# A change to a kernel

A Trainium2 kernel in raw Bass. Each change is traced through the code before it is run; then its result is given, and at the end why.

## The inputs

From the reference program:

~~~python
D_MODEL = 1024
BATCH = 1
SEQ = 256
DEPTH = 1
DEC_BATCH = 8
DEC_SEQ = 4
PAST_LEN = 1024
PAGE_SIZE = 128
ATTN_WIDTH = D_MODEL // 2
SSM_WIDTH = D_MODEL - ATTN_WIDTH
HEAD_DIM = 64
N_HEADS = ATTN_WIDTH // HEAD_DIM
DILATED_GROUPS = ((128, 1), (512, 4), (2048, 16))
MAX_WINDOW = max(w for w, _ in DILATED_GROUPS)
SSM_GROUP = 16
N_SSM_GROUPS = SSM_WIDTH // SSM_GROUP
SSM_STATE = 64
MIX_IN = 3 * ATTN_WIDTH + SSM_WIDTH
N_EXPERTS = 32
TOP_K = 4
D_FF = D_MODEL
SWIGLU_LIMIT = 7.0
SWIGLU_ALPHA = 1.702
MOE_BLOCK = 128
RMS_EPS = 1e-5
NEG_INF = -1e30
kernel_name = "hymba_dilated_s5_moe_step"
~~~

The reference program's inputs, by name, type and shape:

~~~text
x_prompt: float32 [1, 256, 1024]
x_sample: float32 [8, 4, 1024]
cache_k: float32 [1, 8, 1024, 8, 64]
cache_v: float32 [1, 8, 1024, 8, 64]
state_ssm_re: float32 [1, 8, 32, 64]
state_ssm_im: float32 [1, 8, 32, 64]
norm_mix_g: float32 [1, 1024]
w_in: float32 [1, 1024, 2048]
attn_out_norm_g: float32 [1, 512]
ssm_a_re: float32 [1, 32, 64]
ssm_a_im: float32 [1, 32, 64]
ssm_log_dt: float32 [1, 32]
ssm_b_re: float32 [1, 32, 64, 16]
ssm_b_im: float32 [1, 32, 64, 16]
ssm_c_re: float32 [1, 32, 16, 64]
ssm_c_im: float32 [1, 32, 16, 64]
ssm_d: float32 [1, 32, 16]
w_glu: float32 [1, 512, 512]
b_glu: float32 [1, 512]
ssm_out_norm_g: float32 [1, 512]
w_out: float32 [1, 1024, 1024]
norm_ffn_g: float32 [1, 1024]
w_router: float32 [1, 1024, 32]
b_router: float32 [1, 32]
w_moe1: float32 [1, 32, 1024, 2048]
b_moe1: float32 [1, 32, 2048]
w_moe2: float32 [1, 32, 1024, 1024]
b_moe2: float32 [1, 32, 1024]
norm_final_g: float32 [1024]
~~~

## The kernel

This version passes the check below. Parts that the changes do not touch are left out, as marked.

~~~python
from contextlib import ExitStack
import numpy as np
import concourse.bass as bass
from concourse import mybir
F32 = mybir.dt.float32
I32 = mybir.dt.int32
U32 = mybir.dt.uint32
ALU = mybir.AluOpType
ACT = mybir.ActivationFunctionType
AX = mybir.AxisListType.X
P = 128
D = 1024
J = D // P
SEQ, NB, NSEQ = 256, 8, 4
NS = NB * NSEQ
NTOK = SEQ + NS
TILES = [(0, P), (P, P), (SEQ, NS)]
# ... lines 18 to 21 left out
NEXP, TOPK, DFF = 32, 4, 1024
CAP = 32
NQ = D // (P // CAP)
CHUNKS = -(-NTOK // CAP)
# ... lines 26 to 37 left out
NPIECE = 12
NSLOT = 20
TURNS = 5
C_ID, C_GM, C_TRI, C_BP, C_BS, C_IOTA, C_QM = 0, 128, 256, 384, 768, 1600, 1984
C_STACK = 2048
C_TIE, C_PLACE, C_COL = 2080, 2112, 2144
# ... lines 44 to 64 left out
        at = C_BS + 512 + 160 * half
        c[:, at:at + P] = window_bias(qpos - (16 * (r % 32) + r // 32)[None, :])
        s = np.arange(NS)[None, :]
        same = (half * 4 + p // 8 % 4) == s // NSEQ
# ... lines 69 to 80 left out
def places():
    spread = sorted(range(NEXP - FIXED), key=lambda i: int(format(i + 1, "05b")[::-1], 2))
    rank = list(range(NEXP))
# ... lines 84 to 86 left out
def decoder_step(nc, I, O):
    with ExitStack() as ctx:
# ... lines 89 to 108 left out
        ident = con[:, C_ID:C_ID + P]
        tri = con[:, C_TRI:C_TRI + P]
        iota = con[:, C_IOTA:C_IOTA + 384]
        gmask = con[:, C_GM:C_GM + P]
        qmask = con[:, C_QM:C_QM + NB * 8].rearrange("p (b k) -> p b k", b=NB)
        stack = con[:, C_STACK:C_STACK + NEXP]
# ... lines 115 to 123 left out
        at = [3072]
# ... lines 125 to 127 left out
        sel = moe_buf(3 * CAP).rearrange("p (t s) -> p t s", t=3)
        selg = moe_buf(3 * P).rearrange("p (t q s) -> p t q s", t=3, s=CAP)
        pick = moe_buf(CAP)
        xs = moe_buf(NQ)
        xe = moe_buf(NQ).rearrange("p (m c) -> p m c", c=P)
# ... lines 133 to 138 left out
        posm = moe_buf(NEXP * 3).rearrange("p (e t) -> p e t", e=NEXP)
        gate = moe_buf(NEXP * 3).rearrange("p (e t) -> p e t", e=NEXP)
# ... lines 141 to 154 left out
        g_last = kvr_flat[:, 2048:2048 + D]
# ... lines 156 to 186 left out
        ssm_p = mixer[:, 4 * NTOK:4 * NTOK + 1024].rearrange("p (m i r t) -> p m i r t", m=2, i=2, r=2)
# ... lines 188 to 197 left out
        ones = sb("ones", [P, P])
# ... lines 199 to 201 left out
        sums = uni[:, 5760:6336].rearrange("p (a t) -> p a t", a=2)
        lgT = uni[:, 4608:4608 + NTOK]
        kvb = kvg.rearrange("p (b t) -> p b t", b=4)
        st = sb("st", [P, 96])
        gT = sb("gT", [3 * NEXP, P])
        rt_s = routing[:, 0:576].rearrange("p (t k e) -> p t k e", t=3, k=6)
        top = low_buf(3 * 32).rearrange("p (t k) -> p t k", t=3)
        tidx = sb("tidx", [P, 3, 8], U32)
        oh = routing[:, 576:960].rearrange("p (t k e) -> p t k e", t=3, k=TOPK)
        cnt = sb("cnt", [P, NEXP], I32)
        blk_n = sb("blk_n", [P, NEXP], I32)
        nblk = sb("nblk", [P, 2, NEXP])
        names_o = sb("names_o", [P, NEXP], I32)
        put = oh[0:NEXP, 0, :, :]
        rank = st[0:NEXP, 80:84]
        tie_row, place_row = con[0:NEXP, C_TIE:C_TIE + NEXP], con[0:NEXP, C_PLACE:C_PLACE + NEXP]
        tie_col, name_col = con[0:NEXP, C_COL:C_COL + 1], con[0:NEXP, C_COL + 1:C_COL + 2]
        ps = ctx.enter_context(nc.psum_tensor("ps", [P, 8, 512], F32))
        names = """x con prm win0 win1 wglu wout late gff kload0 kload1 vload0 vload1 vload2 vload3 out ss ms
# ... lines 221 to 223 left out
            wo_ps x2 ss3 ms3 rt3 hs3 h hT_ps lg rout gates posps cntr gT_ps gT chain_v chain_p
            gex ysv b2 etab_p etab_v gmx con_rest sc osel o_ev yfin
            sel selg pick gath xs xeT_ps xe hid glin sgm swc midr selT_ps selT mt_ps mt out_ps y comb
            w_used init blks dec""".split()
        S = {n: sem("s_" + n) for n in names}
        s_w = [sem(f"s_w{k}") for k in range(NSLOT)]
        NPRM = 11
        def bc(ap, shape):
            return ap.broadcast_to(shape)
# ... lines 233 to 236 left out
        def angles(pair, r):
            return bc(e_tab[:, r, 2 * pair:2 * pair + 2, :].unsqueeze(2), [P, 2, 2, HALF])
# ... lines 239 to 241 left out
        def slot(turn, k):
            return slots[(NPIECE * turn + k) % NSLOT]
        def landed(turn, k):
            return s_w[(NPIECE * turn + k) % NSLOT]
        def loads(turn, k):
            return 16 * ((NPIECE * turn + k) // NSLOT + 1)
        def piece(e, k):
            if k < 8:
                src = I["w_moe1"][0, bass.ds(e, 1), :, :].rearrange("a (q c m) (g n) -> (a c) q m g n", q=4, m=2, g=2)
                return src[:, k // 2, k % 2]
            src = I["w_moe2"][0, bass.ds(e, 1), :, :].rearrange("a (q c m) n -> (a c) q m n", q=4, m=2)
# ... lines 253 to 259 stand in the diff
                count = eng.value_load(cnt[0:1, bass.ds(e, 1)], min_val=1, max_val=NTOK)
                name = expert_at(eng, e) if named else None
                with eng.Fori(0, 2 * CAP, CAP) as p:
                    with eng.If(count > p):
                        with eng.Fori(p, 2 * p + CAP, CAP) as o:
                            with eng.If(count > 2 * o - p):
                                with eng.Fori(2 * o - p, 6 * o - 4 * p + CAP, CAP) as c:
                                    with eng.If(count > c):
                                        n = eng.snap(done, min_val=0, max_val=NEXP * CHUNKS)
                                        first = nc.s_assert_within(c, 0, CHUNKS * CAP - CAP, skip_runtime_bounds_check_because="p, o, c of the three loops give 0; 1, 2; 3 to 8 times CAP")
                                        block_of(n, turn, name, before, first)
                                        eng.reg_add(done, done, 1)
# ... lines 272 to 277 stand in the diff
        @block.sync
        def _(sp):
            sp.dma_start(x[:, 0:2, :], I["x_prompt"][0].rearrange("(t p) d -> p t d", p=P)).then_inc(S["x"], 16)
            sp.dma_start(x[0:NS, 2, :], I["x_sample"].rearrange("b t d -> (b t) d")).then_inc(S["x"], 16)
            sp.dma_start(con[:, 0:2 * P], I["con"][:, 0:2 * P]).then_inc(S["con"], 16)
            def small(dst, src):
                sp.dma_start(dst, src).then_inc(S["prm"], 16)
            def late(dst, src):
                sp.dma_start(dst, src).then_inc(S["late"], 16)
            wv = I["w_in"][0].rearrange("(p j) (g n) -> p g j n", j=J, g=4)
            with nc.allow_non_contiguous_dma(reason="parameters of a few hundred words"):
# ... lines 289 to 304 left out
                late(bro[:, :], I["b_router"].broadcast_to([P, NEXP]))
# ... lines 306 to 341 left out
            for a, nm in enumerate("kv"):
                sp.dma_start(O[nm + "_p"].rearrange("a b (t p) h e -> p (a b t) (h e)", p=P), kv_rows[:, a, 0:2, :]).then_inc(S["out"], 16)
                sp.dma_start(O[nm + "_s"].rearrange("a b t h e -> (a b t) (h e)"), kv_rows[0:NS, a, 2, :]).then_inc(S["out"], 16)
# ... lines 345 to 350 left out
            sp.dma_start(g_row, I["norm_ffn_g"].broadcast_to([P, D])).then_inc(S["gff"], 16)
            def fill(n):
                turn, k = divmod(n, NPIECE)
                sp.dma_start(slots[n], piece(turn, k)).then_inc(landed(turn, k), 16)
# ... lines 355 to 358 left out
            for t in range(3):
                sp.dma_start(b2_rows[NEXP * t:NEXP * t + NEXP, :], I["b_moe2"][0]).then_inc(S["b2"], 16)
            sp.wait_ge(S["osel"], 1)
            fill(9)
            fill(10)
            sp.wait_ge(S["glu_ps"], 4)
            fill(11)
            sp.wait_ge(S["wo_ps"], 3)
            for q in range(4):
                sp.dma_start(b1_rows[32 * q:32 * q + 32, :].rearrange("p (g n) -> p g n", g=2),
                             I["b_moe1"][0].rearrange("e (g q n) -> e q g n", g=2, q=4)[:, q]).then_inc(S["b2"], 16)
            for n in range(12, 18):
                fill(n)
            sp.wait_ge(S["lgT"], 1)
# ... lines 373 to 381 stand in the diff
                if k < NPIECE - 1:
                    sp.wait_ge(S["w_used"], ahead * (NPIECE - 1) + (k + 1))
                else:
                    sp.wait_ge(S["out_ps"], ahead + 1)
                later, k2 = divmod(k + NSLOT, NPIECE)
                sp.dma_start(slot(turn, k), piece(following[later - 1], k2)).then_inc(landed(turn, k), 16)
            whole, rest = divmod(NEXP * NPIECE - NSLOT, NPIECE)
            def blocks_ahead(e):
                return sp.value_load(blk_n[0:1, bass.ds(e, 1)], min_val=0, max_val=NEXP * CHUNKS)
            sp.wait_ge(S["blks"], 1)
            with sp.Fori(0, whole // TURNS) as g:
                for turn in range(TURNS):
                    e = g * TURNS + turn
                    ahead = blocks_ahead(e)
                    following = [expert_at(sp, e + 1), expert_at(sp, e + 2)]
                    for k in range(NPIECE):
                        refill(turn, following, k, ahead)
            for turn in range(whole % TURNS + 1):
                e = whole // TURNS * TURNS + turn
                ahead = blocks_ahead(e)
# ... lines 402 to 407 stand in the diff
            sp.wait_ge(S["yfin"], 3)
            for q in range(4):
                sp.dma_start(O["y_s"].rearrange("b t d -> (b t) d")[:, NQ * q:NQ * q + NQ], y_quarter[32 * q:32 * q + 32, :]).then_inc(S["out"], 16)
            sp.wait_ge(S["out"], 16 * 14)
        @block.gpsimd
        def _(pool):
            chain = [0]
            def link(ins):
                chain[0] += 1
                ins.then_inc(S["chain_p"], 1)
                pool.wait_ge(S["chain_p"], chain[0])
            tt = pool.tensor_tensor
            pool.memset(rt_s[:, :, :, :], 0.0)
            pool.memset(top[:, :, :], 0.0)
            pool.memset(tidx[:, :, :], 0).then_inc(S["zero"], 1)
            pool.wait_ge(S["exps"], 1)
            link(pool.tensor_copy(e_tab[:, 0, :, 0:1], prm[:, PA_C, :].unsqueeze(2)))
            link(pool.tensor_copy(e_tab[:, 1, :, 0:1], prm[:, PA_S, :].unsqueeze(2)))
            for level in range(4):
                m = 1 << level
                re, im = e_tab[:, 0, :, 0:m], e_tab[:, 1, :, 0:m]
                cr = bc(e_tab[:, 0, :, m - 1:m], [P, NI, m])
                ci = bc(e_tab[:, 1, :, m - 1:m], [P, NI, m])
# ... lines 431 to 441 left out
            ar, ai = (bc(prm[:, n, :].unsqueeze(2), [P, NI, NB]) for n in (PA_AR, PA_AI))
# ... lines 443 to 458 left out
            for pair in range(NPAIR):
                if pair == 3:
                    pool.wait_ge(S["proj_ev"], 8)
                    pool.wait_ge(S["con_rest"], 16)
                    for c in range(4):
                        q = qkvu[:, c, SEQ:].rearrange("p (b t) -> p b t", t=NSEQ).unsqueeze(2)
                        ins = tt(qz[:, c].rearrange("p b (k t) -> p b k t", t=NSEQ), bc(q, [P, NB, 8, NSEQ]),
                                 bc(qmask.unsqueeze(3), [P, NB, 8, NSEQ]), ALU.mult)
# ... lines 467 to 491 left out
            pool.memset(selg, 0.0).then_inc(S["selg"], 1)
            pool.memset(posm, -1.0)
            pool.memset(gate, 0.0).then_inc(S["swc"], 1)
            pool.memset(xs, 0.0).then_inc(S["zero"], 1)
        @block.scalar
        def _(act):
# ... lines 498 to 506 left out
            def features_out(j):
                act.wait_ge(S["xT_ps"], j + 1)
                A(accT[:, j, :], ps[:, 4 + j % 4, 0:NTOK], ACT.Copy, scale=gmx[:, j:j + 1]).then_inc(S["xT_a"], 1)
# ... lines 510 to 532 left out
            for n, c in enumerate([12, 13, 14, 15] + list(range(12))):
                if n == 3:
                    act.wait_ge(S["bT_ps"], 1)
                    A(bT[:, :, :], ps[:, 0:2, :], ACT.Copy).then_inc(S["bT"], 1)
                act.wait_ge(S["proj"], n + 1)
                A(qkvu[:, c, :], ps[:, 4 + n % 2, 0:NTOK], ACT.Copy).then_inc(S["proj_ev"], 1)
# ... lines 539 to 542 left out
                if n == 4:
                    act.wait_ge(S["bus_ps"], 1)
                    A(bus.rearrange("p (k n c) -> p n k c", k=4, n=4), ps[:, 0:4, 0:256].rearrange("p n (k c) -> p n k c", k=4), ACT.Copy).then_inc(S["bus"], 1)
            decays(7)
            act.wait_ge(S["proj_ev"], 16)
            A(kT1[:, :, P:P + NS], qkvu[:, 4:8, SEQ:], ACT.Copy).then_inc(S["kown"], 1)
            for n in range(6):
                a, t = divmod(n, 3)
                rows = TILES[t][1]
                act.wait_ge(S["kvr_ps"], n + 1)
                A(kv_rows[0:rows, a, t, :], ps[0:rows, 4 + n % 2, :], ACT.Copy).then_inc(S["kvr"], 1)
            def key_tile(n):
# ... lines 555 to 557 left out
                A(keys_to(n), ps[:, 4 + n % 2, :].rearrange("p (c n) -> p c n", c=4), ACT.Copy).then_inc(S["ktA"], 1)
# ... lines 559 to 570 left out
            def prompt_out(hh):
                act.wait_ge(S["pt_ps"], hh + 1)
                A(ptb[:, hh % 2, :], ps[:, 6 + hh % 2, 0:3 * P], ACT.Copy).then_inc(S["pt"], 1)
            def probs_out(half):
                act.wait_ge(S["pts_ps"], half + 1)
                A(p_T[:, 0:512], ps[:, 0, :], ACT.Copy)
                A(p_T[:, 512:640], ps[:, 1, 0:P], ACT.Copy)
                A(p_T[0:NS, 640:768], ps[0:NS, 1, P:2 * P], ACT.Copy).then_inc(S["pts"], 1)
            def rows_of(half):
                act.wait_ge(S["pv"], half + 1)
                A(o_s[half], ps[:, 2, :], ACT.Copy).then_inc(S["o_ev"], 1)
# ... lines 582 to 609 left out
            A(st_out[0:NI, 0:2, :], ps[0:NI, 1, 0:2 * P].rearrange("p (r n) -> p r n", r=2), ACT.Copy)
            A(st_out[:, 2:4, :], ps[:, 1, 2 * P:4 * P].rearrange("p (r n) -> p r n", r=2), ACT.Copy).then_inc(S["sto"], 1)
            for b in range(4):
                act.wait_ge(S["glu_ps"], b + 1)
                A(kvb[:, b, :], ps[:, 4 + b, 0:NTOK], ACT.Sigmoid, bias=bgl[:, b:b + 1]).then_inc(S["glu"], 1)
# ... lines 615 to 621 left out
            def early_out(jj):
                act.wait_ge(S["hT_ps"], jj + 1)
                A(accT[:, 2 * jj:2 * jj + 2, 0:P], pairs(jj)[:, :, 0:P], ACT.Copy)
                A(accT[:, 2 * jj:2 * jj + 2, SEQ:], pairs(jj)[:, :, P:P + NS], ACT.Copy).then_inc(S["xT_a"], 1)
# ... lines 626 to 634 left out
                A(st[:, 51 + t:52 + t], st[:, 51 + t:52 + t], ACT.Sqrt).then_inc(S["rt3"], 1)
            early_out(2)
            early_out(3)
            act.wait_ge(S["hT_ps"], 5)
            A(accT[:, 0:4, P:2 * P], ps[:, 4, :].rearrange("p (a n) -> p a n", a=4), ACT.Copy).then_inc(S["xT_a"], 1)
            act.wait_ge(S["hT_ps"], 6)
            act.wait_ge(S["hs3"], 1)
            for t, (_, n) in enumerate(TILES):
                ins = A(h[0:n, t, :], h[0:n, t, :], ACT.Copy, scale=st[0:n, 54 + t:55 + t])
            ins.then_inc(S["hs3"], 1)
# ... lines 645 to 652 stand in the diff
                act.wait_ge(S["selT_ps"], n + 1)
                A(selT, ps[:, 5, 0:3 * P], ACT.Copy).then_inc(S["selT"], 1)
                act.wait_ge(S["out_ps"], n + 1)
                A(y, ps[:, 7, 0:NQ], ACT.Copy).then_inc(S["y"], 1)
            act.wait_ge(S["cntr"], 1)
            total = run_experts(act, act_pass)
            A(st[:, 93:94], st[:, 94:95], ACT.Sqrt)
            act.wait_ge(S["comb"], 3 + 1)
            A(sig, ps[:, 4, 0:NQ], ACT.Square, accum_out=st[:, 62:63]).then_inc(S["ss"], 1)
            act.wait_ge(S["comb"], 3 + 3)
            for t in range(2):
                ins = A(h[:, t, :].rearrange("p (q n) -> p q n", q=4), ps[:, 0:4, NQ * t:NQ * t + NQ], ACT.Square, accum_out=st[:, 60 + t:61 + t])
# ... lines 665 to 668 left out
        def _(dve):
            chain = [0]
            def link(ins):
                chain[0] += 1
                ins.then_inc(S["chain_v"], 1)
                dve.wait_ge(S["chain_v"], chain[0])
            tt, ts, stt = dve.tensor_tensor, dve.tensor_scalar, dve.scalar_tensor_tensor
            dve.memset(ones[:, :], 1.0)
# ... lines 677 to 679 left out
            ts(st[:, 3:6], st[:, 0:3], 1.0 / D, EPS, ALU.mult, ALU.add).then_inc(S["ms"], 1)
            dve.wait_ge(S["rt"], 1)
            link(dve.reciprocal(st[:, 6:9], st[:, 3:6]))
            for t, (_, n) in enumerate(TILES):
                ins = ts(xn[0:n, t, :], x[0:n, t, :], st[0:n, 6 + t:7 + t], None, ALU.mult)
# ... lines 685 to 687 left out
            dtb = bc(ld[0:NI, 0:2].unsqueeze(2), [NI, 2, 64])
# ... lines 689 to 691 left out
            def features_out(j):
                dve.wait_ge(S["xT_ps"], j + 1)
                ts(accT[:, j, :], ps[:, 4 + j % 4, 0:NTOK], gmx[:, j:j + 1], None, ALU.mult).then_inc(S["xT_d"], 1)
# ... lines 695 to 699 left out
            link(ts(prm[:, 11, :], prm[:, PA_TH, :], TWO_PI / 4, None, ALU.add))
# ... lines 701 to 703 left out
            link(ts(kk, two, 1.0 / TWO_PI, ROUND, ALU.mult, ALU.add))
            link(ts(kk, kk, -ROUND, None, ALU.add))
            link(stt(two, kk, -TP_HI, two, ALU.mult, ALU.add))
            link(stt(two, kk, -TP_LO, two, ALU.mult, ALU.add))
            ts(two, two, PI_IN, -PI_IN, ALU.min, ALU.max).then_inc(S["red"], 1)
# ... lines 709 to 713 left out
            gm4 = bc(gmask.unsqueeze(1), [P, 4, P])
            tt(cT[:, 0, :].rearrange("p (b n) -> p b n", b=4), ps[:, 2, :].rearrange("p (b n) -> p b n", b=4), gm4, ALU.mult)
            stt(cT[:, 1, :].rearrange("p (b n) -> p b n", b=4), ps[:, 3, :].rearrange("p (b n) -> p b n", b=4), -1.0, gm4, ALU.mult, ALU.mult).then_inc(S["xn"], 1)
# ... lines 717 to 720 left out
            ts(q(15), q(PA_AR), -1.0, None, ALU.add)
# ... lines 722 to 741 left out
            for g in range(2):
                rows = slice(64 * g, 64 * g + 64)
# ... lines 744 to 771 left out
            for pair in range(NPAIR):
# ... lines 773 to 796 left out
                for k in range(2):
                    first = by_half[:, 1, k, :, 0]
# ... lines 799 to 801 left out
                if pair % 2 and pair >= 3:
                    blk = pair // 2 - 1
                    dve.wait_ge(S["yps"], 2 * (blk + 1))
                    stt(yS[:, blk, 0:SEQ], qkvu[:, 12 + blk, 0:SEQ], dsk[:, blk:blk + 1], ps[:, 2 + blk % 2, 0:SEQ], ALU.mult, ALU.add).then_inc(S["yS_ready"], 1)
            dve.wait_ge(S["yps"], NPAIR)
            stt(yS[:, 3, 0:SEQ], qkvu[:, 15, 0:SEQ], dsk[:, 3:4], ps[:, 3, 0:SEQ], ALU.mult, ALU.add).then_inc(S["yS_ready"], 1)
            def pair_out(hp):
                dve.wait_ge(S["o_ps"], 2 * hp + 2)
                dve.tensor_copy(aT[:, hp, 0:SEQ], ps[:, 3, 0:SEQ]).then_inc(S["aT"], 1)
            def prompt_maxima(hh):
# ... lines 812 to 816 left out
                ts(st[:, 12 + 2 * b:14 + 2 * b], st[:, 10:12], -1.0, None, ALU.mult).then_inc(S["nm"], 1)
            def prompt_normalise(hh):
# ... lines 819 to 822 left out
                ts(prb[:, b, P:], prb[:, b, P:], st[:, 21 + 2 * b:22 + 2 * b], None, ALU.mult).then_inc(S["pn"], 1)
            def sample_maxima(half):
# ... lines 825 to 831 left out
                ts(st[:, 73:74], st[:, 72:73], -1.0, None, ALU.mult).then_inc(S["nms"], 1)
            def sample_normalise(half):
                dve.wait_ge(S["exs"], half + 1)
                link(dve.reciprocal(st[:, 75:76], st[:, 74:75]))
                ts(p_s[half], p_s[half], st[:, 75:76], None, ALU.mult).then_inc(S["pns"], 1)
# ... lines 837 to 882 left out
            for half in range(2):
                for g in range(2):
                    rows = slice(64 * g, 64 * g + 64)
                    dst = aT[rows, :, SEQ + 16 * half:SEQ + 16 * half + 16].rearrange("p c (b t) -> p c b t", t=NSEQ)
                    dve.tensor_copy(dst, sel_o[rows, half, :, :, g, :]).then_inc(S["aTs"], 1)
            dve.wait_ge(S["sqA"], 1)
            dve.wait_ge(S["aTs"], 4)
            tt(aT[:, :, :], aT[:, :, :], bc(gat.unsqueeze(2), [P, 4, NTOK]), ALU.mult).then_inc(S["mixa"], 1)
            dve.tensor_reduce(sums[:, 0, :], sqa.rearrange("p b t -> p t b"), AX, ALU.add)
            for b in range(4):
                dve.wait_ge(S["glu"], b + 1)
                link(tt(sqs[:, b, :], yS[:, b, :], kvb[:, b, :], ALU.mult))
                stt(kvb[:, b, :], yS[:, b, :], gss[:, b:b + 1], kvb[:, b, :], ALU.mult, ALU.mult).then_inc(S["mix"], 1)
            link(tt(sqs, sqs, sqs, ALU.mult))
            dve.tensor_reduce(sums[:, 1, :], sqs.rearrange("p b t -> p t b"), AX, ALU.add).then_inc(S["sq"], 1)
            dve.wait_ge(S["ssq"], 1)
            for t, (_, n) in enumerate(TILES):
                ins = ts(st[0:n, 36 + 2 * t:38 + 2 * t], ps[0:n, 5, 2 * t:2 * t + 2], 1.0 / 512, EPS, ALU.mult, ALU.add)
# ... lines 901 to 903 left out
            for k, t in enumerate(SERVED):
                n = TILES[t][1]
                dve.wait_ge(S["wo_ps"], k + 1)
                if t == 2:
                    for a in range(2):
                        for c in range(2):
                            q = 64 * a + 32 * c
                            xv = x[0:n, t, 512 * c:512 * c + 512]
                            ins = stt(xv, ps[q:q + n, 4, :], st[0:n, 42 + 2 * t + a:43 + 2 * t + a], xv, ALU.mult, ALU.add)
# ... lines 913 to 915 left out
                else:
                    b0 = 4 * t
                    xv = x[0:n, t, :].rearrange("p (a n) -> p a n", a=2)
                    link(stt(xv, ps[0:n, b0:b0 + 2, :], st[0:n, 42 + 2 * t:43 + 2 * t], xv, ALU.mult, ALU.add))
                    stt(xv, ps[0:n, b0 + 2:b0 + 4, :], st[0:n, 43 + 2 * t:44 + 2 * t], xv, ALU.mult, ALU.add).then_inc(S["x2"], 1)
                if k == 0:
                    dve.wait_ge(S["gff"], 16)
# ... lines 923 to 926 left out
                ts(st[:, 51 + t:52 + t], st[:, 48 + t:49 + t], 1.0 / D, EPS, ALU.mult, ALU.add).then_inc(S["ms3"], 1)
                dve.wait_ge(S["rt3"], k + 1)
                ins = dve.reciprocal(st[:, 54 + t:55 + t], st[:, 51 + t:52 + t])
            ins.then_inc(S["hs3"], 1)
            dve.wait_ge(S["hs3"], 1)
# ... lines 932 to 934 left out
            dve.tensor_copy(lgT, ps[:, 5, 0:NTOK]).then_inc(S["lgs"], 1)
            dve.wait_ge(S["zero"], 3)
            dve.wait_ge(S["lg"], 1)
            lg, masks, es = rt_s[:, :, 0, :], rt_s[:, :, 1, :], rt_s[:, :, 2, :]
            for t, (_, n) in enumerate(TILES):
                ins = stt(lg[0:n, t, :], ps[0:n, 6, 32 * t:32 * t + 32], st[0:n, 54 + t:55 + t], bro[0:n, :], ALU.mult, ALU.add)
            link(ins)
            for t, (_, n) in enumerate(TILES):
                ins = dve.max(top[0:n, t, 0:8], lg[0:n, t, :])
            link(ins)
            for t, (_, n) in enumerate(TILES):
                ins = dve.max_index(tidx[0:n, t, :], top[0:n, t, 0:8], lg[0:n, t, :])
            link(ins)
            link(dve.tensor_copy(top[:, :, 16:20], tidx[:, :, 0:4]))
            tt(es, lg, bc(top[:, :, 0:1], [P, 3, NEXP]), ALU.subtract).then_inc(S["rout"], 1)
            o1 = oh
            link(tt(o1, bc(iota[:, 0:NEXP].unsqueeze(1).unsqueeze(1), [P, 3, TOPK, NEXP]), bc(top[:, :, 16:20].unsqueeze(3), [P, 3, TOPK, NEXP]), ALU.is_equal))
            dve.tensor_reduce(masks, o1.rearrange("p t k e -> p t e k"), AX, ALU.add).then_inc(S["mask"], 1)
            dve.wait_ge(S["mask"], 1)
            dve.wait_ge(S["gex"], 1)
# ... lines 955 to 988 stand in the diff
            ts(blk_n[:, :], nblk[:, 1, :], -1.0, None, ALU.add).then_inc(S["blks"], 1)
            def gating(n):
                dve.wait_ge(S["hid"], n)
                ts(glu_b, ps[:, 5, 0:NQ], LIMIT, None, ALU.min).then_inc(S["glin"], 1)
                ts(lin, ps[:, 5, NQ:2 * NQ], LIMIT, -LIMIT, ALU.min, ALU.max).then_inc(S["swc"], 1)
                dve.wait_ge(S["glin"], n)
                dve.wait_ge(S["swc"], n * 2)
                stt(lin, lin, 1.0, glu_b, ALU.add, ALU.mult).then_inc(S["swc"], 1)
                dve.wait_ge(S["swc"], n * 2 + 1)
                dve.wait_ge(S["sgm"], n)
# ... lines 999 to 1023 stand in the diff
            gating(total)
            dve.memset(st[:, 91:92], 0.0).then_inc(S["pick"], 1)
            dve.memset(st[:, 92:93], 0.0).then_inc(S["xs"], 1)
            dve.wait_ge(S["ss"], 3)
            ts(st[:, 63:65], st[:, 60:62], 1.0 / D, EPS, ALU.mult, ALU.add)
            dve.wait_ge(S["ssq"], 2)
            ts(st[:, 65:66], ps[:, 5, 0:1], 1.0 / D, EPS, ALU.mult, ALU.add).then_inc(S["ms"], 1)
            dve.wait_ge(S["rt"], 3)
            dve.wait_ge(S["gff"], 16 * 6)
            dve.reciprocal(st[:, 66:69], st[:, 63:66]).then_inc(S["ms"], 1)
            dve.wait_ge(S["ms"], 4)
            for t in range(2):
                by_quarter = lambda rows: rows.rearrange("p (q n) -> p q n", q=4)
                stt(by_quarter(x[:, t, :]), ps[:, 0:4, NQ * t:NQ * t + NQ], st[:, 66 + t:67 + t], by_quarter(g_last), ALU.mult, ALU.mult).then_inc(S["yfin"], 1)
            stt(y_quarter, ps[:, 4, 0:NQ], st[:, 68:69], g_quarter, ALU.mult, ALU.mult).then_inc(S["yfin"], 1)
        @block.tensor
        def _(pe):
            mm, tp = pe.matmul, pe.transpose
            pe.wait_ge(S["con"], 16)
            pe.wait_ge(S["xn"], 1)
            def features(j):
                if j >= 4:
                    pe.wait_ge(S["xT_a"] if j % 2 else S["xT_d"], j // 2 - 1)
                for t, (t0, n) in enumerate(TILES):
                    ins = tp(ps[:, 4 + j % 4, t0:t0 + n], xn[0:n, t, j::J], ident[0:n, 0:n])
# ... lines 1049 to 1053 left out
            for a, src in enumerate((par[0:NI, 0:P], par[0:NI, P:2 * P], st_out[0:NI, 0, :], st_out[0:NI, 1, :])):
                ins = tp(ps[:, 0, NI * a:NI * a + NI], src, ident[0:NI, 0:NI])
# ... lines 1056 to 1058 left out
            for r in range(2):
                for b in range(4):
                    tp(ps[:, 2 + r, P * b:P * b + P], cnat[:, r, b, :], ident)
                ins = tp(ps[:, 1, P * r:P * r + P], h0row[:, r, :], ident)
            ins.then_inc(S["prmT"], 1)
            blocks = [12, 13, 14, 15] + list(range(12))
            def project(n):
# ... lines 1066 to 1074 left out
                for j in range(J):
                    ins = mm(ps[:, 4 + n % 2, 0:NTOK], w_in[:, c // 4, j, P * (c % 4):P * (c % 4) + P], accT[:, j, :],
# ... lines 1077 to 1081 left out
            for r in range(2):
                for b in range(4):
                    ins = tp(ps[:, r, P * b:P * b + P], xb[:, r, P * b:P * b + P], ident)
# ... lines 1085 to 1088 left out
            def bu(pair):
                if pair >= 1:
                    pe.wait_ge(S["bu_used"], pair)
                for r in range(2):
                    for i in (2 * pair, 2 * pair + 1):
                        rows, blk = slice(32 * (i % 4), 32 * (i % 4) + 32), i // 4
                        ins = mm(ps[:, 6 + i % 2, SEQ * r:SEQ * r + SEQ], bT[rows, r, P * blk:P * blk + P], qkvu[rows, 12 + blk, 0:SEQ], start=True, stop=True)
                ins.then_inc(S["bu"], 1)
            def bu_samples():
                for i in range(NI):
                    rows, blk = slice(32 * (i % 4), 32 * (i % 4) + 32), i // 4
# ... lines 1100 to 1117 left out
            def kv_tokens(n):
                a, t = divmod(n, 3)
                t0, rows = TILES[t]
# ... lines 1121 to 1144 left out
            def scores(b):
# ... lines 1146 to 1154 left out
                for hp in range(4):
                    ins = mm(ps[32 * hp:32 * hp + 32, 1, 0:P + NS], qz[:, hp, b, :], kT1[:, hp, :], start=(b % 4 == 0), stop=(b % 4 == 3),
                             skip_group_check=True)
                ins.then_inc(S["sc"], 1)
            def probs(half):
# ... lines 1160 to 1163 left out
                mm(ps[0:NS, 1, P:2 * P], p_s[half][:, 640:672], by_batch, start=True, stop=True).then_inc(S["pts_ps"], 1)
# ... lines 1165 to 1206 left out
            def prompt_scores(hh):
                b, hp, rows = hh % 2, hh // 2, slice(64 * (hh % 2), 64 * (hh % 2) + 64)
# ... lines 1209 to 1211 left out
                mm(ps[:, 6 + b, P:3 * P], qkvu[rows, hp, P:SEQ], qkvu[rows, 4 + hp, 0:SEQ], start=True, stop=True).then_inc(S["s_ps"], 1)
            def prompt_transposes(hh):
# ... lines 1214 to 1217 left out
                tp(ps[:, 6 + b, 2 * P:3 * P], prb[:, b, 2 * P:3 * P], ident).then_inc(S["pt_ps"], 1)
            def prompt_values(hh):
                b, hp, rows = hh % 2, hh // 2, slice(64 * (hh % 2), 64 * (hh % 2) + 64)
# ... lines 1221 to 1226 left out
                mm(ps[rows, 3, P:SEQ], kv_rows[:, 1, 1, 64 * hh:64 * hh + 64], ptb[:, b, SEQ:], start=False, stop=True, skip_group_check=True).then_inc(S["o_ps"], 1)
# ... lines 1228 to 1282 left out
            for kb in range(4):
                pe.wait_ge(S["mix"], kb + 1)
                for a, src in enumerate((aT, kvb)):
                    for c in range(2):
                        q = 64 * a + 32 * c
                        ins = mm(ps[q:q + 32, 4, :], src[:, kb, SEQ:], w_out[:, 4 * a + kb, 512 * c:512 * c + 512],
                                 start=(kb == 0), stop=(kb == 3), skip_group_check=True)
            ins.then_inc(S["wo_ps"], 1)
            def mixed_rows(t, a):
                t0, src = TILES[t][0], (aT, kvb)[a]
                for kb in range(4):
                    for c in range(2):
                        ins = mm(ps[:, 4 * t + 2 * a + c, :], src[:, kb, t0:t0 + P], w_out[:, 4 * a + kb, 512 * c:512 * c + 512],
# ... lines 1296 to 1301 left out
            for t, (t0, n) in enumerate(TILES):
                for a in range(2):
                    ins = mm(ps[0:n, 5, 2 * t + a:2 * t + a + 1], sums[:, a, t0:t0 + n], ones[:, 0:1], start=True, stop=True)
# ... lines 1305 to 1314 left out
            for j in range(J):
                at = 256 * (j % 2)
                tp(ps[:, j // 2, at:at + P], h[:, 0, j::J], ident)
                ins = tp(ps[:, j // 2, at + P:at + P + NS], h[0:NS, 2, j::J], ident[0:NS, 0:NS])
# ... lines 1319 to 1321 left out
            for j in range(J):
                ins = tp(ps[:, 4 + j // 4, P * (j % 4):P * (j % 4) + P], h[:, 1, j::J], ident)
                if j % 4 == 3:
                    ins.then_inc(S["hT_ps"], 1)
            def residual(q):
                mm(ps[:, q, :].rearrange("p (t n) -> p t n", t=2), ident, x[:, 0:2, NQ * q:NQ * q + NQ], start=True, stop=True, skip_group_check=True)
# ... lines 1328 to 1331 left out
            for k in range(2):
                for q in range(4):
                    j = 4 * k + q
                    ins = mm(ps[32 * q:32 * q + 32, 5, 0:NTOK], wr[:, j, :], accT[:, j, :], start=(k == 0), stop=(k == 1), skip_group_check=True)
            ins.then_inc(S["lgT"], 1)
            residual(1)
            pe.wait_ge(S["lgs"], 1)
            for t, (t0, n) in enumerate(TILES):
                ins = mm(ps[0:n, 6, 32 * t:32 * t + 32], lgT[:, t0:t0 + n], stack, start=True, stop=True)
            ins.then_inc(S["lg"], 1)
            residual(2)
            residual(3)
            for q in range(4):
                mm(ps[32 * q:32 * q + 32, 4, 0:NQ], ident[0:NS, 0:NS], x[0:NS, 2, NQ * q:NQ * q + NQ], start=True, stop=True, skip_group_check=True)
            pe.wait_ge(S["mask"], 1)
            for t, (t0, n) in enumerate(TILES):
# ... lines 1348 to 1382 stand in the diff
                for q in range(4):
                    ins = mm(ps[:, q, NQ * t:NQ * t + NQ], selT[quarter(q), P * t:P * t + P], y[quarter(q), :], start=False, stop=True, skip_group_check=True)
# ... lines 1385 to 1396 stand in the diff
                pe.wait_ge(S["xs"], n + 1)
                for m in range(2):
                    ins = tp(ps[:, 6, NQ + P * m:NQ + P * m + P], xs[:, m::2], ident)
                ins.then_inc(S["xeT_ps"], 1)
            def first_bias():
                for q in range(4):
                    mm(hidden(q), pick[quarter(q), :], b1_rows[quarter(q), :].rearrange("p (g n) -> p g n", g=2), start=True, stop=False, skip_group_check=True)
            def pe_pass(n, turn, e, before, first):
                def first_product(k):
                    pe.wait_ge(landed(turn, k), before + loads(turn, k))
                    for q in range(4):
                        ins = mm(hidden(q), xe[:, k % 2, quarter(k // 2)], slot(turn, k)[:, :, NQ * q:NQ * q + NQ], start=False, stop=(k == 7),
                                 skip_group_check=True)
                    return ins
                def second_product(k):
                    pe.wait_ge(landed(turn, k), before + loads(turn, k))
                    for m in range(2):
                        for q in range(4):
                            ins = mm(ps[quarter(q), 7, 0:NQ], mt[:, m, quarter(k - 8)], slot(turn, k)[:, m, NQ * q:NQ * q + NQ],
                                     start=(k == 8 and m == 0), stop=(k == 11 and m == 1), skip_group_check=True)
                    return ins
                pe.wait_ge(S["xe"], n + 1)
# ... lines 1419 to 1427 left out
                gather(n + 1)
                pe.wait_ge(S["midr"], n + 1)
                for m in range(2):
                    ins = tp(ps[:, 7, P * m:P * m + P], mid[:, m::2], ident)
                ins.then_inc(S["mt_ps"], 1)
                sum_back(2)
                pe.wait_ge(S["selg"], n + 2)
                for t in range(3):
                    ins = tp(ps[:, 5, P * t:P * t + P], selg[:, t, :, :].rearrange("p q s -> p (q s)"), ident)
                ins.then_inc(S["selT_ps"], 1)
                pe.wait_ge(S["mt"], n + 1)
                for k in range(8, NPIECE):
                    ins = second_product(k)
                    if k == NPIECE - 1:
                        ins.then_inc(S["out_ps"], 1)
                    else:
# ... lines 1444 to 1454 stand in the diff
            sum_back(0).then_inc(S["comb"], 1)
            sum_back(1).then_inc(S["comb"], 1)
            pe.wait_ge(S["ss"], 2)
            for q in range(4):
                ins = mm(ps[quarter(q), 5, 0:1], stack, st[:, 62:63], start=True, stop=True)
            ins.then_inc(S["ssq"], 1)
_INS = """x_prompt x_sample cache_k cache_v state_ssm_re state_ssm_im norm_mix_g w_in attn_out_norm_g
    ssm_a_re ssm_a_im ssm_log_dt ssm_b_re ssm_b_im ssm_c_re ssm_c_im ssm_d w_glu b_glu ssm_out_norm_g
    w_out norm_ffn_g w_router b_router w_moe1 b_moe1 w_moe2 b_moe2 norm_final_g""".split()
_OUTS = [("y_p", (1, SEQ, D)), ("y_s", (NB, NSEQ, D)), ("k_p", (1, 1, SEQ, H, HD)), ("v_p", (1, 1, SEQ, H, HD)),
# ... lines 1465 to 1472 left out
    arrays, ins, outs = {}, {}, {}
# ... lines 1474 to 1476 left out
        ins[name] = nc.dram_tensor(f"in_{name}_dram", a.shape, _mybir.dt.from_np(a.dtype), kind="ExternalInput").ap()
# ... lines 1478 to 1482 left out
~~~

## The check

Each version is built for the chip and then run in the instruction-level simulator with its race detector on. The run must end, and the outputs must be finite and agree with the reference within bounds. A version can fail by a data race, a semaphore race, a deadlock, NaN or inf, wrong values, a read of memory that it has not written, or a refusal by the build. The simulator fills memory that was never written with NaN and refuses most reads of bytes that still belong to an earlier tile.

## Change 1, to the kernel above

~~~diff
--- before.py
+++ after.py
@@ -253,7 +253,7 @@
             return src[:, k - 8]
         def expert_at(eng, place):
             return eng.value_load(names_o[0:1, bass.ds(place, 1)], min_val=0, max_val=NEXP - 1)
-        def run_experts(eng, block_of, named=False):
+        def run_experts(eng, block_of, named=False, between=None):
             done = eng.alloc_register()
             eng.reg_mov(done, 0)
             def expert(turn, e, before):
@@ -272,6 +272,8 @@
             with nc.Fori(0, NEXP // TURNS, engines=[eng.engine], hint_back_edge=eng is nc.tensor) as g:
                 for turn in range(TURNS):
                     expert(turn, g * TURNS + turn, g * (16 * TURNS * NPIECE // NSLOT))
+            if between:
+                between()
             for turn in range(NEXP % TURNS):
                 expert(turn, NEXP // TURNS * TURNS + turn, 16 * (NEXP // TURNS * TURNS * NPIECE // NSLOT))
             return eng.snap(done, min_val=NEXP, max_val=NEXP * CHUNKS)
@@ -373,9 +375,7 @@
             fill(18)
             sp.wait_ge(S["cntr"], 1)
             fill(19)
-            sp.wait_ge(S["comb"], 3)
             g_final = I["norm_final_g"].rearrange("(a d) -> a d", a=1)
-            sp.dma_start(g_last, g_final.broadcast_to([P, D])).then_inc(S["gff"], 16)
             for q in range(4):
                 sp.dma_start(g_quarter[32 * q:32 * q + 32, :], g_final[:, NQ * q:NQ * q + NQ].broadcast_to([NS, NQ])).then_inc(S["gff"], 16)
             def refill(turn, following, k, ahead):
@@ -402,6 +402,8 @@
                 following = [expert_at(sp, e + d) for d in (1, 2) if e + d < NEXP]
                 for k in range(NPIECE if turn < whole % TURNS else rest):
                     refill(turn, following, k, ahead)
+            sp.wait_ge(S["comb"], 3)
+            sp.dma_start(g_last, g_final.broadcast_to([P, D])).then_inc(S["gff"], 16)
             for t in range(2):
                 sp.wait_ge(S["yfin"], t + 1)
                 sp.dma_start(O["y_p"][0, P * t:P * t + P, :], x[:, t, :]).then_inc(S["out"], 16)
@@ -645,8 +647,8 @@
             act.wait_ge(S["rout"], 1)
             A(rt_s[:, :, 2, :], rt_s[:, :, 2, :], ACT.Exp).then_inc(S["gex"], 1)
             act.wait_ge(S["gT_ps"], 1)
-            A(gT[0:2 * NEXP, :], ps[0:2 * NEXP, 6, 0:P], ACT.Copy)
-            A(gT[2 * NEXP:, 0:NS], ps[2 * NEXP:3 * NEXP, 6, 0:NS], ACT.Copy).then_inc(S["gT"], 1)
+            A(gT[0:2 * NEXP, :], ps[0:2 * NEXP, 7, SEQ:SEQ + P], ACT.Copy)
+            A(gT[2 * NEXP:, 0:NS], ps[2 * NEXP:3 * NEXP, 7, SEQ:SEQ + NS], ACT.Copy).then_inc(S["gT"], 1)
             def act_pass(n, turn, e, before, first):
                 act.wait_ge(S["glin"], n + 1)
                 A(sig, glu_b, ACT.Sigmoid, scale=ALPHA).then_inc(S["sgm"], 1)
@@ -955,34 +957,57 @@
             link(tt(es, es, masks, ALU.mult))
             link(dve.tensor_reduce(top[:, :, 24:25], es, AX, ALU.add))
             link(dve.reciprocal(top[:, :, 25:26], top[:, :, 24:25]))
-            tt(es, es, bc(top[:, :, 25:26], [P, 3, NEXP]), ALU.mult).then_inc(S["gates"], 1)
-            dve.wait_ge(S["gates"], 1)
+            dve.wait_ge(S["posps"], 1)
+            link(stt(rt_s[:, :, 3, :], ps[:, 7, 0:96].rearrange("p (t e) -> p t e", t=3), 1.0, masks, ALU.add, ALU.mult))
             def by_expert(table, u, n):
                 return table[0:n, :, u].rearrange("p e t -> p t e")
             for u, n in ((slice(0, 2), P), (slice(2, 3), NS)):
+                ins = ts(by_expert(posm, u, n), rt_s[0:n, u, 3, :], -1.0, None, ALU.add)
+            link(ins)
+            slot_of = lambda n: bc(iota[0:n, 0:CAP].unsqueeze(1), [n, 3, CAP])
+            dve.wait_ge(S["selg"], 1)
+            tt(sel, slot_of(P), bc(posm[:, 0, :].unsqueeze(2), [P, 3, CAP]), ALU.is_equal).then_inc(S["sel"], 1)
+            tt(es, es, bc(top[:, :, 25:26], [P, 3, NEXP]), ALU.mult).then_inc(S["gates"], 1)
+            dve.wait_ge(S["posps"], 2)
+            stt(put[:, 0, :], ps[0:NEXP, 5, NTOK:NTOK + 32], float(NEXP), tie_row, ALU.mult, ALU.add)
+            link(stt(rank[:, 0:1], ps[0:NEXP, 5, NTOK + 32:NTOK + 33], float(NEXP), tie_col, ALU.mult, ALU.add))
+            link(ts(put[:, 1, :], put[:, 0, :], rank[:, 0:1], None, ALU.is_gt))
+            link(dve.tensor_reduce(rank[:, 1:2], put[:, 1, :], AX, ALU.add))
+            link(ts(put[:, 1, :], place_row, rank[:, 1:2], None, ALU.is_equal))
+            ts(put[:, 2, :], put[:, 1, :], name_col, None, ALU.mult)
+            ts(put[:, 3, :], put[:, 1, :], ps[0:NEXP, 5, NTOK + 32:NTOK + 33], None, ALU.mult).then_inc(S["gates"], 1)
+            dve.wait_ge(S["gates"], 1)
+            for u, n in ((slice(0, 2), P), (slice(2, 3), NS)):
                 ins = dve.tensor_copy(by_expert(gate, u, n), es[0:n, u, :])
+            link(ins)
             def in_all_quadrants(table):
                 for q in range(1, 4):
                     ins = dve.tensor_copy(table[32 * q:32 * q + 32, :, 2], table[0:NS, :, 2])
                 return ins
+            dve.tensor_copy(pick, bc(stack[:, 0:1], [P, CAP])).then_inc(S["pick"], 1)
+            dve.wait_ge(S["gath"], 1)
+            dve.tensor_copy(xs, ps[:, 6, 0:NQ]).then_inc(S["xs"], 1)
+            dve.wait_ge(S["gT_ps"], 2)
+            dve.tensor_copy(names_o[:, :], ps[:, 5, 384:416])
+            ts(cnt[:, :], ps[:, 5, 416:448], 1.0, None, ALU.max)
+            link(ts(nblk[:, 0, :], ps[:, 5, 416:448], 1.0, (CAP - 1) / 2, ALU.max, ALU.add))
+            dve.tensor_copy(st[:, 80:81], st[:, 81:82]).then_inc(S["cntr"], 1)
+            dve.wait_ge(S["xeT_ps"], 1)
+            dve.tensor_copy(xe, ps[:, 6, NQ:2 * NQ].rearrange("p (m c) -> p m c", c=P)).then_inc(S["xe"], 1)
+            in_all_quadrants(gate)
+            link(in_all_quadrants(posm))
+            for q in range(1, 4):
+                rows = slice(CAP * q, CAP * q + CAP)
+                ins = tt(sel[rows, 2, :], iota[rows, 0:CAP], bc(posm[rows, 0, 2:3], [CAP, CAP]), ALU.is_equal)
             link(ins)
-            in_all_quadrants(gate)
-            dve.wait_ge(S["posps"], 1)
-            link(stt(rt_s[:, :, 3, :], ps[:, 7, 0:96].rearrange("p (t e) -> p t e", t=3), 1.0, masks, ALU.add, ALU.mult))
-            for u, n in ((slice(0, 2), P), (slice(2, 3), NS)):
-                ts(by_expert(posm, u, n), rt_s[0:n, u, 3, :], -1.0, None, ALU.add)
-            stt(put[:, 0, :], ps[0:NEXP, 7, 96:128], float(NEXP), tie_row, ALU.mult, ALU.add)
-            link(stt(rank[:, 0:1], ps[0:NEXP, 7, 128:129], float(NEXP), tie_col, ALU.mult, ALU.add))
-            link(ts(put[:, 1, :], put[:, 0, :], rank[:, 0:1], None, ALU.is_gt))
-            link(dve.tensor_reduce(rank[:, 1:2], put[:, 1, :], AX, ALU.add))
-            link(ts(put[:, 1, :], place_row, rank[:, 1:2], None, ALU.is_equal))
-            ts(put[:, 2, :], put[:, 1, :], name_col, None, ALU.mult)
-            ts(put[:, 3, :], put[:, 1, :], ps[0:NEXP, 7, 128:129], None, ALU.mult).then_inc(S["gates"], 1)
-            link(in_all_quadrants(posm))
-            dve.wait_ge(S["gT_ps"], 2)
-            dve.tensor_copy(names_o[:, :], ps[:, 7, 192:224])
-            ts(cnt[:, :], ps[:, 7, 224:256], 1.0, None, ALU.max).then_inc(S["cntr"], 1)
-            link(ts(nblk[:, 0, :], ps[:, 7, 224:256], 1.0, (CAP - 1) / 2, ALU.max, ALU.add))
+            def gated_selection(gb):
+                for q in range(P // CAP):
+                    rows = slice(CAP * q, CAP * q + CAP)
+                    tt(selg[:, 0:2, q, :], sel[:, 0:2, :], gb[:, 0:2, :], ALU.mult)
+                    ins = tt(selg[rows, 2, q, :], sel[rows, 2, :], gb[rows, 2, :], ALU.mult)
+                ins.then_inc(S["selg"], 1)
+            dve.wait_ge(S["sel"], 1)
+            gated_selection(bc(gate[:, 0, :].unsqueeze(2), [P, 3, CAP]))
             link(ts(nblk[:, 0, :], nblk[:, 0, :], 1.0 / CAP, ROUND, ALU.mult, ALU.add))
             link(ts(nblk[:, 0, :], nblk[:, 0, :], -ROUND, None, ALU.add))
             link(dve.tensor_tensor_scan(nblk[:, 1, :], ones[:, 0:NEXP], nblk[:, 0, :], 0.0, ALU.mult, ALU.add))
@@ -999,25 +1024,22 @@
                 tt(mid, lin, sig, ALU.mult).then_inc(S["midr"], 1)
                 dve.wait_ge(S["mt_ps"], n)
                 dve.tensor_copy(mt, ps[:, 7, 0:NQ].rearrange("p (m c) -> p m c", c=P)).then_inc(S["mt"], 1)
-            def dve_pass(n, turn, e, before, first):
+            def next_block(n, e, first):
                 ib = bc(iota[:, bass.ds(first, CAP)].unsqueeze(1), [P, 3, CAP])
                 pb = bc(posm[:, bass.ds(e, 1), :].rearrange("p e t -> p (e t)").unsqueeze(2), [P, 3, CAP])
                 dve.wait_ge(S["selg"], n + 1)
                 tt(sel, ib, pb, ALU.is_equal).then_inc(S["sel"], 1)
-                with dve.If(n > 0):
-                    gating(n)
+                gating(n)
                 dve.tensor_copy(pick, bc(stack[:, bass.ds(e, 1)], [P, CAP])).then_inc(S["pick"], 1)
                 dve.wait_ge(S["gath"], n + 1)
                 dve.tensor_copy(xs, ps[:, 6, 0:NQ]).then_inc(S["xs"], 1)
                 dve.wait_ge(S["xeT_ps"], n + 1)
                 dve.tensor_copy(xe, ps[:, 6, NQ:2 * NQ].rearrange("p (m c) -> p m c", c=P)).then_inc(S["xe"], 1)
                 dve.wait_ge(S["sel"], n + 1)
-                gb = bc(gate[:, bass.ds(e, 1), :].rearrange("p e t -> p (e t)").unsqueeze(2), [P, 3, CAP])
-                for q in range(P // CAP):
-                    rows = slice(CAP * q, CAP * q + CAP)
-                    tt(selg[:, 0:2, q, :], sel[:, 0:2, :], gb[:, 0:2, :], ALU.mult)
-                    ins = tt(selg[rows, 2, q, :], sel[rows, 2, :], gb[rows, 2, :], ALU.mult)
-                ins.then_inc(S["selg"], 1)
+                gated_selection(bc(gate[:, bass.ds(e, 1), :].rearrange("p e t -> p (e t)").unsqueeze(2), [P, 3, CAP]))
+            def dve_pass(n, turn, e, before, first):
+                with dve.If(n > 0):
+                    next_block(n, e, first)
             dve.wait_ge(S["cntr"], 1)
             total = run_experts(dve, dve_pass, named=True)
             dve.memset(st[:, 90:91], 0.0).then_inc(S["sel"], 1)
@@ -1348,35 +1370,44 @@
                 for u in range(t + 1):
                     m = TILES[u][1]
                     w = tri[0:m, 0:n] if u == t else ones[0:m, 0:n]
-                    mm(ps[0:n, 7, 32 * t:32 * t + 32], w, rt_s[0:m, u, 1, :], start=(u == 0), stop=(u == t))
+                    ins = mm(ps[0:n, 7, 32 * t:32 * t + 32], w, rt_s[0:m, u, 1, :], start=(u == 0), stop=(u == t))
+            ins.then_inc(S["posps"], 1)
             for u in range(3):
                 m = TILES[u][1]
-                ins = mm(ps[0:NEXP, 7, 96:128], ones[0:m, 0:NEXP], rt_s[0:m, u, 1, :], start=(u == 0), stop=(u == 2))
+                mm(ps[0:NEXP, 5, NTOK:NTOK + 32], ones[0:m, 0:NEXP], rt_s[0:m, u, 1, :], start=(u == 0), stop=(u == 2))
             for u in range(3):
                 m = TILES[u][1]
-                ins = mm(ps[0:NEXP, 7, 128:129], rt_s[0:m, u, 1, :], ones[0:m, 0:1], start=(u == 0), stop=(u == 2))
+                ins = mm(ps[0:NEXP, 5, NTOK + 32:NTOK + 33], rt_s[0:m, u, 1, :], ones[0:m, 0:1], start=(u == 0), stop=(u == 2))
             ins.then_inc(S["posps"], 1)
+            def quarter(q):
+                return slice(CAP * q, CAP * q + CAP)
+            def gather(n):
+                pe.wait_ge(S["sel"], n + 1)
+                for t in range(3):
+                    for q in range(4):
+                        ins = mm(ps[quarter(q), 6, 0:NQ], sel[:, t, :], h[:, t, NQ * q:NQ * q + NQ], start=(t == 0), stop=(t == 2), skip_group_check=True)
+                ins.then_inc(S["gath"], 1)
+            pe.wait_ge(S["hs3"], 2)
+            gather(0)
             pe.wait_ge(S["gates"], 1)
             for t, (t0, n) in enumerate(TILES):
-                ins = mm(ps[NEXP * t:NEXP * t + NEXP, 6, 0:n], rt_s[0:n, t, 2, :], ident[0:n, 0:n], start=True, stop=True)
+                ins = mm(ps[NEXP * t:NEXP * t + NEXP, 7, SEQ:SEQ + n], rt_s[0:n, t, 2, :], ident[0:n, 0:n], start=True, stop=True)
             ins.then_inc(S["gT_ps"], 1)
-            pe.wait_ge(S["gT"], 1)
-            pe.wait_ge(S["b2"], 16 * 7)
+            pe.wait_ge(S["gates"], 2)
+            mm(ps[:, 5, 384:448], ones[0:NEXP, :], put[:, 2:4, :], start=True, stop=True).then_inc(S["gT_ps"], 1)
             def second_bias(t):
                 e0, n = NEXP * t, TILES[t][1]
                 for q in range(4):
                     out = ps[:, q, NQ * t:NQ * t + NQ] if t < 2 else ps[32 * q:32 * q + 32, 4, 0:NQ]
                     ins = mm(out, gT[e0:e0 + NEXP, 0:n], b2_rows[e0:e0 + NEXP, NQ * q:NQ * q + NQ], start=False, stop=True, skip_group_check=True)
                 ins.then_inc(S["comb"], 1)
-            second_bias(0)
-            pe.wait_ge(S["gates"], 2)
-            mm(ps[:, 7, 192:256], ones[0:NEXP, :], put[:, 2:4, :], start=True, stop=True).then_inc(S["gT_ps"], 1)
-            second_bias(2)
-            pe.wait_ge(S["comb"], 2)
-            second_bias(1)
-            pe.wait_ge(S["cntr"], 1)
-            def quarter(q):
-                return slice(CAP * q, CAP * q + CAP)
+            def second_biases():
+                pe.wait_ge(S["gT"], 1)
+                second_bias(0)
+                second_bias(2)
+                pe.wait_ge(S["comb"], 2)
+                second_bias(1)
+                pe.wait_ge(S["comb"], 3)
             def sum_back(t):
                 if t == 2:
                     return mm(ps[:, 4, 0:NQ], selT[:, 2 * P:], y, start=False, stop=True, skip_group_check=True)
@@ -1385,12 +1416,6 @@
                 return ins
             def hidden(q):
                 return ps[quarter(q), 5, :].rearrange("p (g n) -> p g n", g=2)
-            def gather(n):
-                pe.wait_ge(S["sel"], n + 1)
-                for t in range(3):
-                    for q in range(4):
-                        ins = mm(ps[quarter(q), 6, 0:NQ], sel[:, t, :], h[:, t, NQ * q:NQ * q + NQ], start=(t == 0), stop=(t == 2), skip_group_check=True)
-                ins.then_inc(S["gath"], 1)
             def gathered_columns(n):
                 pe.wait_ge(S["pick"], n + 1)
                 pe.wait_ge(S["selT"], n + 1)
@@ -1444,11 +1469,11 @@
                         ins.then_inc(S["w_used"], 1)
                 gathered_columns(n + 1)
                 first_bias()
-            pe.wait_ge(S["hs3"], 2)
-            gather(0)
             gathered_columns(0)
+            pe.wait_ge(S["cntr"], 1)
+            pe.wait_ge(S["b2"], 16 * 7)
             first_bias()
-            total = run_experts(pe, pe_pass)
+            total = run_experts(pe, pe_pass, between=second_biases)
             pe.wait_ge(S["y"], total + 1)
             pe.wait_ge(S["selT"], total + 1)
             sum_back(2).then_inc(S["comb"], 1)
~~~

### Trace

1. The hunks, in order.
- `run_experts` gains `between`, called after the five-turn loop and before the `NEXP % TURNS` tail.
- SP: the `comb` wait and the `g_last` load move behind all refills; the `g_quarter` loads stay where they were.
- ACT: the `gT` evacuation reads bank 7, columns 256 to 383, in place of bank 6.
- DVE prologue: `posm` and `sel` come first, then gates, placement and all of block 0 (`pick`, `xs`, `xe`, `selg`), with index 0 as expert. Placement counts come from bank 5, columns 288 to 320, and broadcast names and counts from bank 5, columns 384 to 447. `cntr` moves to a copy of `st[:, 81:82]` into `st[:, 80:81]`.
- DVE pass: everything sits under `If(n > 0)`.
- PE: `posps` is raised twice, `gather(0)` moves up, and the biases go into `second_biases`, which becomes `between`.

2. Does expert 0 stand at place 0? The old pass used the name from `names_o`; the new prologue uses `posm[:, 0, :]`, `gate[:, 0, :]` and `stack[:, 0:1]`. SP's `fill(n)` already loads `piece(turn, k)` with the literal turn: fills 0 to 11 are expert 0 and 12 to 19 are expert 1. `places()` sorts only `NEXP - FIXED` experts. The passing kernel's weights for place 0 are therefore expert 0's, and the selection agrees. `cnt` is at least 1, so place 0 has a block with first = 0, and `iota[:, 0:CAP]` matches.

3. DVE and PE waits in the prologue, run by hand. DVE waits `posps` 1, reads bank 7, writes `posm`, waits `selg` 1 (Pool's memset), and raises `sel` to 1 and `gates` to 1. It waits `posps` 2, reads bank 5 and raises `gates` to 2. It raises `pick` to 1, then waits `gath` 1. PE raises `posps` to 1 and 2, waits `hs3` 2 and `sel` 1, gathers, waits `gates` 1 and 2, and raises `gT_ps` to 1 and 2. `hs3` 2 comes from ACT before its Exp on `rout`, and DVE already passed `gex`, which follows it. PE then waits `pick` 1, `selT` 1 and `xs` 1; DVE gives `xs` after `gath`. `xeT_ps` 1 releases DVE. No circle appears; `selT` 1 is an initial increment on left-out lines, needed before the change as well.

4. Counts after the prologue: `sel` 1, `pick` 1, `xs` 1, `xe` 1, `selg` 2. At n = 1, `next_block` waits `selg` 2, raises `sel` to 2, gates block 0, and waits `gath` 2 and `xeT_ps` 2. At n = 17 it waits `selg` 18 and raises it to 19. After the last, `gating(total)` and dummy increments follow as before. The numbers continue exactly.

5. Is `sel` right before the quadrant copies? In the first write, rows 32 to 127 of t = 2 hold `posm` = -1 from Pool's memset, ordered by `zero` 3, so `sel` is 0 there. The old form had copies of the selection there, so the gather over 128 rows needed h to be zero in those rows; zeros times that stay right. After `gath` 1 the three quadrants are rewritten from linked `posm` copies, before `gated_selection`. PE's read of `sel` is finished by then, so no write meets a reader.

6. Bank 5. `lgT` in columns 0 to 287 was copied out before `lgs`. The counts fill 288 to 320 on partitions 0 to 31. DVE's last read of them raises `gates` to 2, and only then does PE write 384 to 447. DVE reads these after `gT_ps` 2. Could `first_bias` start while DVE still reads? PE waits `cntr` 1, raised after the linked `nblk` read, with `names_o` and `cnt` earlier on the same FIFO. That closes it. The PSUM page of the Trainium skill says `first_mm` clears bits and not data, so column neighbours survive.

7. Bank 7. The gate transposes follow `gates` 1, issued after DVE's linked read of columns 0 to 95. ACT reads 256 to 383 after `gT_ps` 1. PE no longer waits `gT` before the passes; can its first `mt` transpose in bank 7 meet ACT's read? That transpose waits `midr` 1; `midr` needs DVE's `sgm` 1; `sgm` is raised by an ACT instruction behind both `gT` copies. ScalarE is strict FIFO by the Trainium skill's PSUM page, so the read precedes the write.

8. Bank 6. DVE's logits read precedes `sel`; the gather waits `sel` 1. `xs` is copied after `gath` 1, the transposes wait `xs` 1, and `xe` is read after `xeT_ps` 1. `gather(1)` waits `sel` 2. Closed.

9. `second_biases` after 30 experts (32 // 5 × 5). It adds with `start=False` into banks 0 to 4, where residuals set the bits; addition in another order changes only rounding. Row tiles: `sum_back(0)` and `sum_back(1)` use row quarter q into bank q, while `second_bias(0)` uses rows 0 to 31 into all four banks. Could they overlap? Between them lie `mt_ps`, DVE's copy and the `mt` wait, with matmuls in program order; where exactly the sums sit in the first half of the pass is left out, but `sum_back(2)` is printed before that wait and the others are not among the later printed lines. After the biases, `comb` 2 separates tiles 0 and 1 and `comb` 3 separates the tail. `first_bias` just before writes bank 5 alone.

10. `comb` totals: 3 from the biases, then 4, 5, 6; ACT waits 4 and 6. SP's wait for 3 comes after refills for e = 30 (whole = 30, rest = 4), whose pieces PE consumes after `between`. PE does not need `g_last`. `gff` still totals 6 × 16: one `g_row`, four quarters and one `g_last`, so DVE's final wait holds. The four quarters lose their `comb` wait; the place of `g_quarter` and of `b2_rows` is on left-out lines, so an overlap is not shown. `b2` 7 × 16 is awaited before `first_bias`, so `b1_rows` and `b2_rows` have landed.

11. Is `st[:, 81:82]` written in rows 32 to 127? `rank` writes only rows 0 to 31. The initial writes of `st` fall on lines left out after `dve.memset(ones...)`. Printed lines already read whole columns written by row count, and `st[:, 94:95]` for a dummy Sqrt has no printed writer, which fits a whole memset of `st`. No printed line shows an unwritten read.

12. The riskiest access on the printed lines is ACT's bank 7 read without PE's early `gT` wait, closed by the `sgm` to `midr` chain. Left-out placement of `g_quarter` and the initialisation of `st` remain the doubt. The forecast is that the version passes.

Verdict before the run: it passes the check (chance of passing: 79 in 100).

### Result

The version passed the check.

## Why change 1 passed

A near version failed with a data race:

~~~text
PsumBankConflict: PSUM bank conflict (core 0): PE WRITE(ps) and the earlier PE WRITE(ps) both use PSUM bank 0, partitions 0-31, and nothing orders them: the earlier instruction is PE instruction #5538 and engine PE is only synchronized with PE instructions through #5537. PSUM collision: two Tensor Engine matmuls from different row tiles (stationary operands at SBUF partitions 32 and 0, tiling mode 32x128) write the same PSUM bank quadrant (partitions 0-127 and 0-127) without ordering. The PE array runs different row tiles of one tiling mode concurrently; on trn2 this is NRT error 1004 (PSUM_COLLISION) at 4 or more fp32 columns per matmul and silently wrong sums at 1-2 columns.
[cut]
~~~

From that version to this one:

~~~diff
--- before.py
+++ after.py
@@ -1408,4 +1408,5 @@
                 pe.wait_ge(S["comb"], 2)
                 second_bias(1)
+                pe.wait_ge(S["comb"], 3)
             def sum_back(t):
                 if t == 2:
~~~

The most fragile place is the moved bias block. `second_biases` now runs between two experts' passes, so its matmuls are followed by the `sum_back` matmuls of the next pass, which add into the same banks.

`second_bias(1)` has e0 = 32: its stationary operand is `gT[e0:e0 + NEXP, 0:n]`, rows 32 to 63, and it writes banks 0 to 3. `sum_back(0)` and `sum_back(1)` take `selT[quarter(q), ...]`, so q = 0 is row tile 0 writing bank 0. These are different row tiles on one bank. The message and the PSUM and TensorE pages say different row tiles may run at once, and the message gives the result: a collision, with matmul issue order not enough.

The line that keeps it right is the last `pe.wait_ge(S["comb"], 3)` in `second_biases`; `second_bias(1)` raises `comb` to 3 on its last matmul. The near version lacks just that line. Its message names operands at partitions 32 and 0, bank 0, which likely means `second_bias(1)` with q = 0 and a `sum_back` matmul with q = 0; no pair is named. Inside the block, `pe.wait_ge(S["comb"], 2)` already separates `second_bias(0)`, row tile 0, from `second_bias(1)`.

No chip run is printed.

The trace in hindsight. The forecast was right. Step 9 decided it: it set the row tiles against each other and closed the later side with "`comb` 3 separates the tail". 

Step 12 ranked the bank 7 read as riskiest, though the near version broke at the place step 9 had closed.

Steps that name left-out lines: 3 (the first `selT` increment), 9 (where `sum_back(0)` and `sum_back(1)` sit in a pass), 10 (where `g_quarter` lies) and 11 (whether all rows of `st` are initialised). The clean run settles the `g_quarter` and `st` doubts for the simulator only.

To carry over. When matmuls with 32-row stationary operands are moved next to others of the same tiling mode that write the same PSUM bank and quadrant from another row tile, check that a wait or an explicit drain that covers the earlier group's completion stands on both sides of the moved block; program order on PE does not suffice.
